# A change to a kernel

A Trainium2 kernel in raw Bass. Each change is traced through the code before it is run; then its result is given, and at the end why.

## The inputs

From the reference program:

~~~python
D_MODEL = 1024
BATCH = 1
SEQ = 256
DEPTH = 2
N_A_LAYERS = DEPTH // 2
N_B_LAYERS = DEPTH - N_A_LAYERS
HEAD_DIM = 64
RWKV_HEADS = D_MODEL // HEAD_DIM
DECAY_LORA = 64
AAA_LORA = 64
GATE_LORA = 160
ATTN_HEADS = D_MODEL // HEAD_DIM
KV_HEADS = 4
GROUP = ATTN_HEADS // KV_HEADS
WINDOW = 128
BLOCK = 128
D_FF = 2816
CONV_WIDTH = 3
RMS_EPS = 1e-6
GN_EPS = 64e-5
NEG_INF = -1e30
N_MIXERS = 2
CHUNK = 128
GMLP_WIDTH = 2 * D_MODEL
GMLP_GROUPS = 8
GMLP_GROUP_DIM = GMLP_WIDTH // GMLP_GROUPS
FOX_HEAD_DIM = 64
FOX_HEADS = D_MODEL // FOX_HEAD_DIM
FOX_WIDTH = FOX_HEADS * FOX_HEAD_DIM
Q_BLOCK = 128
D_FF_2 = 4 * D_MODEL
N_GMLP = (DEPTH + 1) // 2
N_FOX = DEPTH // 2
LN_EPS = 1e-5
_drawn_inputs = setup_inputs
def setup_inputs(seed=0):
    out = dict(first_inputs(seed))
    for name, value in second_inputs(seed + 1).items():
        if name != "x":
            out[name + "_2"] = value
    return out
def setup_inputs(seed=0):
    import zlib
    import numpy as np
    out = dict(_drawn_inputs(seed))
    spreads = {}
    factors = {'w_decay1': 8.0,
     'w_decay2': 8.0,
     'sinks': 5.565,
     'conv_b': 3.408,
     'gmlp_ln_g_2': 8.0,
     'gmlp_ln_b_2': 8.0,
     'fox_q_g_2': 30.947,
     'fox_k_g_2': 33.54,
     'mix_norm_g_2': 5.824,
     'mlp_norm_g_2': 3.805}
    for name, (base, spread) in spreads.items():
        noise = np.random.default_rng([zlib.crc32(name.encode()), seed]).standard_normal(out[name].shape)
        drawn = base * np.exp(spread * noise) if base else spread * noise
        out[name] = __import__('jax').numpy.asarray(drawn.astype(out[name].dtype))
    for name, factor in factors.items():
        out[name] = (out[name] * factor).astype(out[name].dtype)
    return out
~~~

## The kernel

This version passes the check below. Parts that the changes do not touch are left out, as marked.

~~~python
from contextlib import ExitStack
import concourse.bass as bass
from concourse import mybir
ACT = mybir.ActivationFunctionType
ALU = mybir.AluOpType
F32 = mybir.dt.float32
F32R = mybir.dt.float32r
AXX = mybir.AxisListType.X
P = 128
T = 256
NT = T // P
D = 1024
NF = D // P
H = 16
HD = 64
# ... lines 16 to 23 left out
V_NORM, V_MU, V_KVG, V_FQ, V_FK = 0, 64, 200, 208, 209
V_W0, V_A0, V_KK, V_KA, V_RK, V_MIX, V_MLP = 128, 136, 144, 152, 160, 168, 184
V_CW, V_CB, V_SPARE = 256, 520, 608
S_R, S_K, S_A, S_W, S_H, S_X, S_MA, S_MB = 0, 2048, 4096, 6144, 8192, 10248, 12296, 14344
# ... lines 28 to 30 left out
AT_S, AT_PT, AT_ST = 12288, 13440, 14208
# ... lines 32 to 35 left out
def weight_stream(A):
    slots, at = [], {}
    def u(w, c):
        return ("U", w, c)
# ... lines 40 to 42 left out
        at[name] = len(slots)
# ... lines 44 to 62 left out
        w, wd = A["w_up"][l], A["w_down"][l]
        phase(f"ffn{l}", skewed([[u(w, 256 * p), u(w, FF1 + 256 * p)] for p in range(NP1)],
                                [d(wd, 256 * p) for p in range(NP1)]))
    ffn(0)
    phase("kvd", [("DK", A["w_kv"], 512 * g) for g in range(2)])
    phase("q", [u(A["w_q"][0], 256 * q) for q in range(4)])
    phase("ao", [d(A["w_o_attn"][0], 256 * q) for q in range(4)])
    ffn(1)
    gin = A["gmlp_w_in_2"][0]
    phase("gv", [d(gin, 256 * q, 2048 + 1024 * h) for h in range(2) for q in range(4)])
    phase("gu", [u(gin, 256 * p) for p in range(NPG)])
    phase("gd", [d(A["gmlp_w_out_2"][0], 256 * p) for p in range(NPG)])
    def mlp(l):
        phase(f"mlp{l}", skewed([[u(A["mlp_w1_2"][l], 256 * p)] for p in range(NP2)],
                                [d(A["mlp_w2_2"][l], 256 * p) for p in range(NP2)]))
    mlp(0)
    fin = A["fox_w_in_2"][0]
    phase("fk", [d(fin, 256 * q, 1024) for q in range(4)])
    phase("fq", [d(fin, 256 * q) for q in range(4)])
    phase("fg", [d(fin, 256 * q, 3072) for q in range(4)])
    phase("fv", [d(fin, 256 * q, 2048) for q in range(4)])
    phase("fo", [d(A["fox_w_out_2"][0], 256 * q) for q in range(4)])
    mlp(1)
    return slots, at
def core_stages():
    def prepare(n):
        both = [0, 1]
        def st(name, gs=both):
            return [(name, n, g) for g in gs]
        return (st("sb") + st("ad") + st("sk", [0]) + st("a2") + st("sk", [1]) + st("tok") +
                [x for g in both for x in st("x1", [g]) + st("a4", [g])] +
                [x for g in both for x in st("x2", [g]) + st("a8", [g])] + st("rv") + st("yk") +
# ... lines 95 to 112 stand in the diff
    special = [n for n, s in enumerate(slots) if s[0] in ("L1A", "L1G", "L2", "G2")]
    def unit0(n):
        return 2 * (n - sum(s < n for s in special))
    unit_slot = [(n, j) for n in range(len(slots)) if n not in special for j in range(2)]
    stages = core_stages()
    stage_no = {s: k for k, s in enumerate(stages)}
    with ExitStack() as ctx:
        def sb(name, shape, dt=F32):
            return ctx.enter_context(nc.sbuf_tensor(name, shape, dt))
        def sem(name):
            return ctx.enter_context(nc.semaphore(name))
        x_sb = sb("x_sb", [P, NT, D])
        xs = sb("xs", [P, NT, D])
        raw = sb("raw", [P, RAW, 2048])
        uhi = sb("uhi", [P, RING, 1024], F32R)
        ulo = sb("ulo", [P, RING, 1024], F32R)
        xn_hi = sb("xn_hi", [P, NF, T], F32R)
        xn_lo = sb("xn_lo", [P, NF, T], F32R)
        xm_hi = sb("xm_hi", [P, NF, T], F32R)
        xm_lo = sb("xm_lo", [P, NF, T], F32R)
        sc_ = sb("scratch", [P, SCRATCH])
        gb = sb("gb", [P, 3, D])
        vec = sb("vec", [P, 640])
        ident = sb("ident", [P, P])
        ones = sb("ones", [P, P])
        bones = sb("bones", [P, P])
        causal = sb("causal", [P, P])
        tm = sb("tm", [P, 5, HD])
        stat = sb("stat", [P, 48])
        epsc = sb("epsc", [P, 4])
        lh = sb("lh", [P, T])
        tg = sb("tg", [P, 2, T])
        sm = sb("sm", [P, 128])
        ps = ctx.enter_context(nc.psum_tensor("ps", [P, 4096], F32))
        def S(off, n=2048):
            return sc_[:, off:off + n]
        def bank(b, n=512, off=0):
            return ps[:, 512 * b + off:512 * b + off + n]
        def acc(tok, half=None, base=0):
# ... lines 152 to 166 left out
        eS = sm[:, 80:104].rearrange("p (f c) -> p f c", c=3)
        omka = sm[:, 104:112]
        fqs = stat[:, 40:41]
        YG = S(S_R).rearrange("p (n c) -> p n c", c=D)
        S0 = S(S_W, 512).rearrange("p (f i) -> p f i", i=HD)
        def by_head(ap):
            return ap.rearrange("p (h i) -> p h i", i=HD)
        def by_pair(ap):
            return ap.rearrange("p (j u i) -> p j u i", u=2, i=HD)
        CORE_SLOT = {"Ad": 0, "A4": 0, "Xn": 0, "AdT": 1, "A4T": 1, "L": 1, "A2": 2, "A8": 2, "LT": 2,
                     "A2T": 3, "A8I": 3, "L2T": 3, "X": 4, "Z1": 4, "AoT": 5, "Z": 6}
        def core_buf(g, name):
            s = CORE_SLOT[name]
            return by_head(raw[:, (at["v"] + 2 * g + s // 4) % RAW, 512 * (s % 4):512 * (s % 4) + 512])
        def core_keys():
            return gb[:, 0:2, :].rearrange("p g (h k t) -> p g h k t", k=2, t=HD)
        def ra_view(u, jt, c):
            v = sc_[64 * u:64 * u + 64, 0:16384].rearrange("p (a b) -> p a b", b=8192)
            return v[:, :, T * jt + c.start:T * jt + c.stop]
        def core_kept(n, g, name):
            if n:
                v = f3(S(S_A if name == "ArbT" else S_K))[:, 4 * g:4 * g + 4, 0:P]
                return v.rearrange("p j (u t) -> p j u t", t=HD)
            r = S(S_W + 512 * (g + 1), 512) if name == "TT" else                 raw[:, (at["v"] + 2 * g + 1) % RAW, 1536:2048]
            return r.rearrange("p (j u t) -> p j u t", u=2, t=HD)
        def core_u(n):
            return S(S_X + 1024 * n, 1024)
        def core_tok(n, k):
            return S(S_X + 2048 + 2048 * n + 1024 * k, 1024)
        CORE_MM = {"ad": (("AdT", None),), "a2": (("AdT", "Ad"), ("Ad", "AdT")), "x1": (("A2", "X"),),
                   "a4": (("A2T", "A2"), ("A2", "A2T")), "x2": (("A4", "X"),), "a8": (("A4T", "A4"),),
                   "x3": (("A8", "X"),), "xn": (("X", "A8I"),), "l": (("Xn", "AoT"), ("AoT", "Xn")),
                   "l2": (("L", "LT"),), "z1": (("LT", "Z"),), "z2": (("L2T", "Z1"),)}
        CORE_NEED = {"ad": ["sb"], "a2": ["ad"], "x1": ["a2"], "a4": ["a2"], "x2": ["a4", "x1"], "a8": ["a4"],
                     "x3": ["a8", "x2"], "xn": ["x2"], "l": ["xn"], "l2": ["l"], "z1": ["l", "x3"],
                     "z2": ["l2", "z1"], "rv": ["sk"], "yk": ["sk"]}
        CORE_BANKS = {"sb": 2, "sk": 2, "a2": 2, "a4": 2, "l": 2, "tok": 2, "rs": 2, "y": 0, "ys": 0, "yk": 0}
# ... lines 204 to 209 stand in the diff
                turn += 1
                ring_total[b] += 1
                ring_bank[k].append(b)
                ring_use[k].append(ring_total[b])
        head_cols = xs[:, 0, 0:P].rearrange("p (f h) -> p f h", h=H)
        head_rows = xs[0:H, 1, :].rearrange("p (f c) -> p f c", c=P)
        def swa_kz(g, u):
            return S(W_KZ).rearrange("p (g u t) -> p g u t", u=2, t=T)[:, g, u, :]
        def fox_z(off):
            return S(off, 4096).rearrange("p (f u t) -> p f u t", u=2, t=T)
        def att_P(h):
            return S(AT_S + 384 * (h % 3), 384)
        def att_PT(h):
            return S(AT_PT + 384 * (h % 2), 384)
        def hid(buf, k):
            return buf[:, 2 * k:2 * k + 2, :]
        def ffn_buf(q):
            return 2 if q == NP1 - 1 else q % 2
        landed = [sem(f"landed{i}") for i in range(RAW)]
        hi_done = sem("hi_done")
        lo_done = sem("lo_done")
        unit_done = sem("unit_done")
        x_in = [sem(f"x_in{n}") for n in range(NT)]
        gains_in = sem("gains_in")
        consts_in = sem("consts_in")
        gb_in = [sem(f"gb_in{i}") for i in range(3)]
        built = sem("built")
        heads_built = sem("heads_built")
        pool_step = sem("pool_step")
        vec_ps = sem("vec_ps")
        vec_done = sem("vec_done")
        x_ready = sem("x_ready")
# ... lines 242 to 275 left out
        core_ps = sem("core_ps")
        moved = [sem(f"moved{b}") for b in range(4)]
# ... lines 278 to 341 left out
        def kind(n):
            return "D" if slots[n][0] in ("D", "DK") else "U"
# ... lines 344 to 375 left out
        def mm(o, l, r, start, stop):
            return nc.tensor.matmul(o, l, r, start=start, stop=stop, skip_group_check=True)
        def u_unit(pe, m, o, mhi, mlo, i=None, first_split=None, split_done=xlo_done):
            u = 0 if i is None else 12 * i
            pe.wait_ge(lo_done, u + m + 1)
            for k in range(NF):
# ... lines 382 to 384 left out
                mm(o, wh, mhi[:, k, :], k == 0, False)
                mm(o, wh, mlo[:, k, :], False, False)
                last = mm(o, wl, mhi[:, k, :], False, k == NF - 1)
            return last.then_inc(unit_done, 1)
        def d_unit(pe, m, lhi, llo, first, final, i=None, base=0):
# ... lines 390 to 392 left out
            for tok in range(NT):
                t = slice(P * tok, P * tok + P)
                for half in range(2):
                    c = slice(512 * half, 512 * half + 512)
                    mm(acc(tok, half, base), lhi[:, t], wh[:, c], first, False)
                    mm(acc(tok, half, base), lhi[:, t], wl[:, c], False, False)
                for half in range(2):
                    c = slice(512 * half, 512 * half + 512)
                    last = mm(acc(tok, half, base), llo[:, t], wh[:, c], False, final)
            return last.then_inc(unit_done, 1)
        def d_last_pair(pe, m, lhi, llo, base=0):
            for tok in range(NT):
                t = slice(P * tok, P * tok + P)
                for j in range(2):
# ... lines 407 to 409 left out
                    for half in range(2):
                        c = slice(512 * half, 512 * half + 512)
                        mm(acc(tok, half, base), lhi[:, j, t], wh[:, c], False, False)
                        mm(acc(tok, half, base), lhi[:, j, t], wl[:, c], False, False)
                    for half in range(2):
                        c = slice(512 * half, 512 * half + 512)
                        last = mm(acc(tok, half, base), llo[:, j, t], wh[:, c], False, j == 1)
# ... lines 417 to 432 left out
        def _(sp):
            for n in range(NT):
                sp.dma_start(x_sb[:, n, :], A["x"][0][P * n:P * n + P, :]).then_inc(x_in[n], 16)
            def load(n, i=None):
                s = slots[n]
                if n >= RAW:
# ... lines 439 to 443 left out
                    if at["v"] <= o < at["v"] + 4:
                        sp.wait_ge(core_ps, len(stages))
# ... lines 446 to 450 left out
                if s[0] == "U":
# ... lines 452 to 502 left out
        def _(pool):
            steps = [0]
            def step(ins):
                steps[0] += 1
                ins.then_inc(pool_step, 1)
                pool.wait_ge(pool_step, steps[0])
# ... lines 509 to 554 left out
            for h in range(2):
                r = slice(64 * h, 64 * h + 64)
# ... lines 557 to 564 left out
            def row(dst, src, s):
                n = src.shape[-1]
                pool.dma_start(dst, src.to_broadcast([P, n])).then_inc(s, 16)
            g = A["norm_g"]
            pool.wait_ge(core_ps, stage_no[("yk", 1, 1)] + 1)
# ... lines 570 to 585 left out
            pool.dma_start(S(AT_SINK, H), A["sinks"][0:1, :].to_broadcast([P, H])).then_inc(aux_in, 16)
# ... lines 587 to 590 left out
            pool.dma_start(S(G_BS, 1024), A["gmlp_b_s_2"].rearrange("a g t -> a (g t)").to_broadcast([P, 1024]))\
                .then_inc(aux_in, 16)
            pool.dma_start(S(G_LG, 2048), A["gmlp_ln_g_2"][0:1, :].to_broadcast([P, 2048])).then_inc(aux_in, 16)
            pool.dma_start(S(G_LB, 2048), A["gmlp_ln_b_2"][0:1, :].to_broadcast([P, 2048])).then_inc(aux_in, 16)
# ... lines 595 to 622 left out
        def _(pe):
# ... lines 624 to 657 left out
            def head_sums(sq, b):
                for f in range(NF):
                    last = mm(bank(b, T)[0:H, :], head_cols[:, f, :], sq[:, f, :], f == 0, f == NF - 1)
                last.then_inc(fsum_ps, 1)
            def spread(row, b0, done):
                for b in range(4):
                    for t in range(2):
                        last = mm(bank(b0 + b, T, T * t), head_rows[:, 2 * b + t, :], row, True, True)
# ... lines 666 to 674 left out
            for j in range(2):
                for k in range(NF):
                    pe.wait_ge(lmix_done, NF * j + k + 1)
                    last = mm(bank(j, T)[64 * j:64 * j + 64, :], l1a[:, 128 * k + 64 * j:128 * k + 64 * j + 64],
# ... lines 679 to 685 left out
            for j in range(2):
                pe.wait_ge(lora_done, j + 1)
                for q in range(4):
                    pe.wait_ge(proj_done, 4 + 4 * j + q - 3)
                    for t in range(2):
                        f = 2 * q + t
                        hj = slice(64 * j, 64 * j + 64)
                        last = mm(bank(4 + q, T, T * t), l2[hj, P * f:P * f + P], lh[hj, :], True, True)
# ... lines 694 to 697 left out
            for c0, c1 in ((0, 128), (128, 160)):
                for k in range(NF):
                    last = mm(bank(2 + c0 // 128, T)[0:c1 - c0, :], l1g[:, 160 * k + c0:160 * k + c1],
# ... lines 701 to 707 left out
            def before_v(k):
# ... lines 709 to 711 left out
                if k == 3:
                    pe.wait_ge(krecip_done, 1)
                    spread(k_norm, 4, core_ps)
            d_gemm(pe, "v", xn_hi, xn_lo, before=before_v)
            pe.wait_ge(rk_done, 1)
            pe.wait_ge(moved[0], 1)
            rk = f3(S(S_W))
            for tok in range(NT):
                for f in range(NF):
                    last = mm(bank(4, 2, 16 * tok + 2 * f), rk[:, f, P * tok:P * tok + P], rks[:, f, :], True, True)
            last.then_inc(core_ps, 1)
            pe.wait_ge(ops_done, 1)
            pe.wait_ge(v_done, 2)
            def wait_moved(stage):
                k = stage_no[stage]
                for b, use in zip(ring_bank[k], ring_use[k]):
                    pe.wait_ge(moved[b], use)
            rt, kt_, bt, at_ = (f3(S(q)) for q in (S_R, S_K, S_A, S_H))
            a8_stages = [st for st in stages if st[0] == "a8"]
            def core(name, i, g):
                k = stage_no[(name, i, g)]
                for b, use in zip(ring_bank[k], ring_use[k]):
                    if use > 1:
                        pe.wait_ge(moved[b], use - 1)
                o = [bank(4 + b) for b in ring_bank[k]]
                halves = [slice(0, 64), slice(64, 128)]
                if name in CORE_NEED:
                    for r in CORE_NEED[name]:
                        wait_moved((r, i, g))
                if name in ("sb", "sk"):
                    for j in range(4):
                        jt = 4 * g + j
                        for h in range(2):
                            for u in range(2):
                                hh, c = (h + u) % 2, slice(128 * i + 64 * ((h + u) % 2), 128 * i + 64 * ((h + u) % 2) + 64)
                                last = mm(o[u][halves[hh], 128 * j:128 * j + 128],
                                          (bt if name == "sb" else kt_)[halves[u], jt, c], ra_view(u, jt, c), True, True)
                elif name in CORE_MM:
                    if name == "xn":
                        pe.wait_ge(a8i_done, a8_stages.index(("a8", i, g)) + 1)
                    for e in range(8):
                        for n, (l, r) in enumerate(CORE_MM[name]):
                            for hh in halves:
                                rhs = ident[hh, hh] if r is None else core_buf(g, r)[hh, e, :]
                                last = mm(o[n][hh, HD * e:HD * e + HD], core_buf(g, l)[hh, e, :], rhs, True, True)
                elif name in ("rv", "yk"):
                    for e in range(8):
                        head = 8 * g + e
                        for hh in halves:
                            oo = o[0][hh, HD * e:HD * e + HD] if name == "rv" else                                 bank(2 * i + e % 2)[hh, HD * (head // 2):HD * (head // 2) + HD]
                            last = mm(oo, core_keys()[hh, g, e, int(name == "rv"), :],
                                      xs[hh, i, HD * head:HD * head + HD], name == "rv" or head < 2,
                                      name == "rv")
                elif name == "tok":
                    for q in range(2):
                        for j in range(4):
                            last = nc.tensor.transpose(o[q][:, P * j:P * j + P],
                                                       (bt, kt_)[g][:, 4 * q + j, P * i:P * i + P], ident[:, :])
# ... lines 770 to 800 stand in the diff
                                V, U = xs[hh, n, hc], core_u(n)[hh, hc]
                                if name == "y":
                                    oo = bank(2 * n + u)[hh, HD * j:HD * j + HD]
# ... lines 804 to 811 stand in the diff
            pe.wait_ge(landed[special[3] % RAW], landed_at(special[3]))
            for b in range(4):
                pe.wait_ge(moved[b], ring_total[b])
            g2 = raw[:, special[3] % RAW, :]
            for tok in range(NT):
                for half in range(2):
                    o = bank(4 + 2 * tok + half)
                    mm(o, tg0[:, P * tok:P * tok + P], g2[:, 512 * half:512 * half + 512], True, False)
                    last = mm(o, tg1[0:32, P * tok:P * tok + P], g2[0:32, 1024 + 512 * half:1536 + 512 * half],
                              False, True)
                last.then_inc(gate_ps, 1)
            pe.wait_ge(y_done, 2)
            transposes(1, YG)
            def before_o(k):
                pe.wait_ge(xlo_done, 8 if k == NF - 2 else k + 1)
            d_gemm(pe, "o", xn_hi, xn_lo, base=4, by_token=True, before=before_o)
            def conv_ffn(l, split):
                m0, HP0 = unit0(at[f"ffn{l}"]), l * NP1
                def up(p, i=None):
                    k = 0 if i is None else 2 * i
                    m = m0 if p == 0 else m0 + 4 + 6 * (p - 1) if p < NP1 - 1 else m0 + 6 * NP1 - 10
                    for part in range(2):
                        if p >= 2:
                            pe.wait_ge(tap_done, 2 * k + 2 * (HP0 + p) - 3 + part)
                        for j in range(2):
                            u_unit(pe, m + 2 * part + j, bank(4 + 2 * (p % 2) + part, T, T * j),
                                   xn_hi, xn_lo, i, split if p == 0 and part == 0 and j == 0 else None)
                def down(q, i=None):
                    pe.wait_ge(hlo_done, (0 if i is None else 2 * i) + HP0 + q + 1)
                    m = m0 + 8 + 6 * q if q < NP1 - 3 else m0 + 6 * (NP1 - 1) + 2 * (q - NP1 + 3)
                    b = ffn_buf(q)
                    if q == NP1 - 1:
                        d_last_pair(pe, m, hid(xm_hi, b), hid(xm_lo, b))
# ... lines 845 to 865 left out
            for e in range(4):
# ... lines 867 to 869 left out
                for j in range(2):
                    k = 2 * e + j
                    for tok in range(NT):
                        t, o = slice(P * tok, P * tok + P), bank(4 + tok)
                        mm(o, xm_hi[:, k, t], wh[:, j, :], k == 0, False)
                        mm(o, xm_hi[:, k, t], wl[:, j, :], False, False)
                        last = mm(o, xm_lo[:, k, t], wh[:, j, :], False, k == NF - 1)
# ... lines 877 to 888 left out
            def attention(a, name, q, k, v):
# ... lines 890 to 899 left out
                for h in range(H + 3):
                    if h < H:
# ... lines 902 to 905 left out
                        mm(o[:, 0:128], qh[:, 0:128], kh[:, 0:128], True, True)
                        mm(o[:, 128:384], qh[:, 128:256], kh, True, True).then_inc(att_ps, 1)
# ... lines 908 to 916 left out
                    if h >= 3:
# ... lines 918 to 920 left out
                        mm(bank(o, 64, oc), pt[:, 0:128], v(0, g), True, True)
                        mm(bank(o + 1, 64, oc), pt[:, 128:256], v(0, g), True, False)
                        mm(bank(o + 1, 64, oc), pt[:, 256:384], v(1, g), False, True).then_inc(att_o, 1)
# ... lines 924 to 963 left out
            def spatial(p):
# ... lines 965 to 969 left out
                for j in range(2):
                    for n in range(NT):
                        last = mm(o[:, T * j + P * n:T * j + P * n + P], vg[:, n, (2 * p + j) * P:(2 * p + j + 1) * P],
# ... lines 973 to 1030 left out
            def forget_logits():
# ... lines 1032 to 1035 left out
                for k in range(NF):
                    last = mm(o, wf[:, k, :], f3(S(F_V))[:, k, :], k == 0, k == NF - 1)
# ... lines 1038 to 1073 left out
        def _(act):
# ... lines 1075 to 1080 left out
            def step(ins):
                steps[0] += 1
                ins.then_inc(act_step, 1)
                act.wait_ge(act_step, steps[0])
            A_ = nc.scalar.activation
# ... lines 1086 to 1091 left out
            def rms(n, tok):
                A_(xs[:, tok, :], x_sb[:, tok, :], ACT.Square, accum_out=stat[:, tok:tok + 1]).then_inc(sq_done, 1)
                act.wait_ge(sq_done, NT * n + tok + 1)
                A_(stat[:, 2 + tok:3 + tok], stat[:, tok:tok + 1], ACT.Sqrt, bias=epsc[:, 0:1], scale=1.0 / D)\
                    .then_inc(rms_done, 1)
            def out_rms(k, tok, base):
                n = NT * (NT * k + tok)
                s0, s1, s2 = (stat[:, c + tok:c + tok + 1] for c in (8, 28, 30))
                A_(S(1024 * tok, 512), acc(tok, 0, base), ACT.Square, scale=D ** -0.5, accum_out=s0).then_inc(hsq_done, 1)
# ... lines 1101 to 1103 left out
                A_(S(1024 * tok + 512, 512), acc(tok, 1, base), ACT.Square, scale=D ** -0.5, accum_out=s2)\
# ... lines 1105 to 1122 left out
            def split_x(s, e, g, dst=xn_hi):
                for b in range(4):
# ... lines 1125 to 1127 left out
                    for f in range(2):
                        src = bank(b, T, T * f)
                        sc = 1.0 if g is None else col(g + 2 * b + f)
                        A_(dst[:, 2 * b + f, :], src, ACT.Copy, scale=sc).then_inc(xhi_done, 1)
            def proj(name, dst, pairs=4, scale=1.0, func=ACT.Copy, between=None, squares=None,
                     square_cols=None, after=None):
                m0 = unit0(at[name])
                for q in range(pairs):
# ... lines 1136 to 1138 left out
                    last = A_(dst[:, 2 * q:2 * q + 2, :], o, func, scale=scale)
                    if square_cols is not None:
                        for t in range(2):
                            last = A_(squares[:, 2 * q + t, :], o[:, t, :], ACT.Square,
                                      scale=col(square_cols + 2 * q + t))
# ... lines 1144 to 1161 left out
            for b in range(4):
                act.wait_ge(tr_done, b + 1)
                for f in range(2):
                    A_(hT[:, 2 * b + f, 1:T + 1], bank(b, T, T * f), ACT.Copy,
                       scale=col(V_NORM + 2 * b + f)).then_inc(hT_done, 1)
# ... lines 1167 to 1193 left out
            def decays():
                act.wait_ge(dd_done, 1)
                A_(S(S_X), S(S_MA), ACT.Exp, scale=-KAPPA)
                A_(eS, eS, ACT.Exp, scale=-KAPPA)
                act.wait_ge(dd_done, 2)
                A_(S(S_MB), S(S_MB), ACT.Exp, scale=-KAPPA)
            def decays_back():
                step(A_(S(S_MA), S(S_MA), ACT.Exp, scale=KAPPA))
                act.sem_inc(ee_done, 1)
            def key_scale():
                act.wait_ge(proj_done, 12)
                for f in range(NF):
                    last = A_(f3(S(S_W))[:, f, :], f3(S(S_A))[:, f, :], ACT.Identity, scale=col(V_KA + f),
# ... lines 1207 to 1216 left out
            act.wait_ge(core_ps, 5)
            A_(sm[:, 16:48], bank(4, 32), ACT.Copy).then_inc(moved[0], 1)
# ... lines 1219 to 1221 left out
            for k, (name, i, g) in enumerate(stages):
                if name not in (*core_act, "rv", "tok", "u"):
                    continue
                act.wait_ge(core_ps, k + 1)
                for q, b in enumerate(ring_bank[k]):
                    o = bank(4 + b)
                    if name in core_act:
                        ins = A_(core_buf(g, core_act[name][q]), by_head(o), ACT.Copy)
                    elif name == "rv":
                        ins = A_(core_u(i)[:, 512 * g:512 * g + 512], o, ACT.Copy)
                    elif name == "tok":
                        ins = A_(core_tok(i, g)[:, 512 * q:512 * q + 512], o, ACT.Copy)
                    else:
                        hh = slice(64 * (i % 2), 64 * (i % 2) + 64)
                        ins = A_(core_u(i // 2)[hh, 512 * g:512 * g + 512], o[hh, :], ACT.Copy)
                    ins.then_inc(moved[b], 1)
            for c in range(NT):
# ... lines 1239 to 1241 left out
                A_(stat[:, 32:48], stat[:, 16:32], ACT.Sqrt, bias=epsc[:, 1:2], scale=1.0 / HD)\
# ... lines 1243 to 1247 left out
            def conv_ffn(l):
                m0, HP0 = unit0(at[f"ffn{l}"]), l * NP1
                caf = [S(C_A, 512).rearrange("p (f t) -> p f t", t=T), S(C_B, 512).rearrange("p (f t) -> p f t", t=T)]
                def taps(q, i=None):
# ... lines 1252 to 1254 left out
                    for part in range(2):
                        for t in range(2):
                            k = part * 22 + 2 * q + t
                            w = vec[:, bass.ds(V_CW + (3 * l + 2) * 44 + k + c, 1)]
                            last = A_(caf[part][:, t, :], bank(4 + 2 * (q % 2) + part, T, T * t), ACT.Copy, scale=w)
# ... lines 1260 to 1302 left out
            for tok in range(NT):
                k_tok = bank(4 + tok, 256).rearrange("p (g c) -> p g c", c=HD)
                A_(kdup[:, tok, :, :, :], k_tok.unsqueeze(2).to_broadcast([P, 4, 2, HD]), ACT.Copy)\
# ... lines 1306 to 1314 left out
            proj("q", f3(S(W_Q)), scale=SCALE, between=swa_keys)
            warm(ACT.Exp)
            def attention(a, name, fox):
                N0, m0 = 16 * a, unit0(at[name])
                st = S(AT_ST, 160).rearrange("p (h k) -> p h k", k=10)
# ... lines 1320 to 1324 left out
                for h in range(H):
                    act.wait_ge(att_nm, N0 + h + 1)
                    pt = att_P(h)
                    if not fox:
                        A_(st[:, h, 8:10], st[:, h, 2:4], ACT.Exp, bias=S(AT_SINK, H)[:, h:h + 1])
                    A_(pt[:, 0:128], pt[:, 0:128], ACT.Exp, bias=st[:, h, 2:3], accum_out=st[:, h, 4:5])
                    A_(pt[:, 128:384], pt[:, 128:384], ACT.Exp, bias=st[:, h, 3:4],
                       accum_out=st[:, h, 5:6]).then_inc(att_exp, 1)
# ... lines 1333 to 1361 left out
            A_(stat[:, 24:26], stat[:, 22:24], ACT.Sqrt, bias=epsc[:, 2:3], scale=1.0 / 2048).then_inc(gstd_done, 1)
# ... lines 1363 to 1416 left out
            def head_rms(which):
                act.wait_ge(fss_done, 2 * which + 2)
                o = 64 * which
                A_(sm[:, o + 32:o + 64], sm[:, o:o + 32], ACT.Sqrt, bias=epsc[:, 0:1], scale=1.0 / HD)\
                    .then_inc(frms_done, 1)
            def head_half(which, b0, dst, g):
                for b in range(4):
                    act.wait_ge(ft_ps, 4 * which + b + 1)
                    A_(fox_z(dst)[0:64, 2 * b:2 * b + 2, 0, :], f3(bank(b0 + b))[0:64], ACT.Copy, scale=g[0:64, :])\
# ... lines 1426 to 1445 left out
            step(A_(t1, t1, ACT.Exp, scale=-1.0))
# ... lines 1447 to 1463 left out
        def _(dve):
# ... lines 1465 to 1470 left out
            def step(ins):
                steps[0] += 1
                ins.then_inc(dve_step, 1)
                dve.wait_ge(dve_step, steps[0])
                return ins
            TT, TS, STT = nc.vector.tensor_tensor, nc.vector.tensor_scalar, nc.vector.scalar_tensor_tensor
# ... lines 1477 to 1484 left out
            def norm(n, nxt_units=None):
                for tok in range(NT):
                    dve.wait_ge(rms_done, NT * n + tok + 1)
                    step(nc.vector.reciprocal(stat[:, 4 + tok:5 + tok], stat[:, 2 + tok:3 + tok]))
                    for c in ((slice(0, D),), (slice(0, D // 2), slice(D // 2, D)))[tok]:
# ... lines 1490 to 1501 left out
            def out_norm(n, nxt_units, k, row, loads, base=0):
                dve.wait_ge(gb_in[row], 16 * loads)
                for tok, (s, v) in enumerate(((tok_ps, n), (unit_done, nxt_units))):
# ... lines 1505 to 1510 left out
                    STT(x_sb[:, tok, :], xs[:, tok, :], stat[:, 12 + tok:13 + tok], x_sb[:, tok, :], ALU.mult, ALU.add)\
                        .then_inc((x_tok, x_ready)[tok], 1)
            def add_out(n, nxt_units, base=0):
                for tok, (s, v) in enumerate(((tok_ps, n), (unit_done, nxt_units))):
                    dve.wait_ge(s, v)
                    TT(x_sb[:, tok, :], x_sb[:, tok, :], acc(tok, base=base), ALU.add)\
# ... lines 1517 to 1528 left out
            def mix(k, dst, done=None):
                for f in range(NF):
                    last = STT(f3(S(dst))[:, f, :], f3(S(S_X))[:, f, :], col(V_MU + 8 * k + f), hT[:, f, 1:T + 1],
                               ALU.mult, ALU.add)
# ... lines 1533 to 1565 left out
            TS(omka, vec[:, V_KA:V_KA + 8], -1.0, 1.0, ALU.mult, ALU.add)
# ... lines 1567 to 1570 left out
            for k in range(4 * NF):
                last = nc.vector.tensor_tensor_scan(G4[:, k, :], ones[:, 0:HD], S(S_W)[:, HD * k:HD * k + HD], 0.0,
                                                    ALU.mult, ALU.add)
# ... lines 1574 to 1577 left out
            step(TT(eS, gend[:, :, 0:3], gmid[:, :, 0:3], ALU.subtract))
            TT(eS, eS, gmid[:, :, 1:4], ALU.add)
# ... lines 1580 to 1582 left out
            TT(S(S_MA).rearrange("p (k t) -> p k t", t=HD), G4,
               sm[:, 48:80].unsqueeze(2).to_broadcast([P, 4 * NF, HD]), ALU.subtract).then_inc(dd_done, 1)
# ... lines 1585 to 1606 left out
            dve.wait_ge(core_ps, 4)
            for q in range(4):
                kk = f3(S(S_H))[:, 2 * q:2 * q + 2, :]
                TT(kk, kk, f3(bank(4 + q)), ALU.mult).then_inc(moved[q], 1)
            for q in range(4):
                dve.wait_ge(moved[q], 1)
# ... lines 1613 to 1617 left out
            upto(26)
            dve.wait_ge(ops_done, 1)
            def heads8(mask):
                return tm[:, mask:mask + 1, :].to_broadcast([P, 4, HD])
            def half_heads(ap, u):
                return ap.rearrange("p (j u) t -> p j u t", u=2)[:, :, u, :]
            for k, (name, i, g) in enumerate(stages):
                if name not in ("sb", "sk", "x1", "x2", "a8", "x3", "z1", "z2", "rs", "st"):
                    continue
                if name != "a8":
                    dve.wait_ge(core_ps, k + 1)
                o = [bank(4 + b) for b in ring_bank[k]]
                if name == "a8":
                    dve.wait_ge(moved[ring_bank[k][0]], ring_use[k][0])
                    TT(core_buf(g, "A8I"), core_buf(g, "A8"), tm[:, 4:5, :].to_broadcast([P, 8, HD]), ALU.add)\
                        .then_inc(a8i_done, 1)
                    continue
                if name in ("sb", "sk"):
                    for u in range(2):
                        v = o[u].rearrange("p (j k t) -> p j k t", k=2, t=HD)
                        if name == "sk":
                            dst = core_keys()[:, g].rearrange("p (j u) k t -> p j u k t", u=2)[:, :, u]
                            ins = TT(dst, v, tm[:, 0:2, :].unsqueeze(1).to_broadcast([P, 4, 2, HD]), ALU.mult)
                        else:
                            last = TT(half_heads(core_buf(g, "AdT"), u), v[:, :, 1, :], heads8(2), ALU.mult)
                            if u == 1:
                                step(last)
                                TT(core_buf(g, "X"), core_buf(g, "AdT"), tm[:, 4:5, :].to_broadcast([P, 8, HD]), ALU.add)
                            TT(half_heads(core_buf(g, "AoT"), u), v[:, :, 1, :], heads8(3), ALU.mult)
                            ins = TT(core_kept(i, g, "ArbT")[:, :, u, :], v[:, :, 0, :], heads8(0),
                                     ALU.mult)
                        ins.then_inc(moved[ring_bank[k][u]], 1)
# ... lines 1650 to 1667 stand in the diff
                    if dst is None:
                        ins = TT(core_kept(i, g, "TT"), core_buf(g, a).rearrange("p (j u) t -> p j u t", u=2),
                                 o[0].rearrange("p (j u t) -> p j u t", u=2, t=HD), ALU.add)
                    else:
                        ins = TT(core_buf(g, dst), core_buf(g, a), o8, ALU.add)
                ins.then_inc(moved[ring_bank[k][0]], 1)
            def h16(ap):
                return ap.rearrange("p (h i) -> p h i", i=HD)
            def b16(ap):
                return ap.unsqueeze(2).to_broadcast([P, H, HD])
            dve.wait_ge(core_ps, len(stages))
            dve.wait_ge(gb_in[1], 16)
            dve.wait_ge(gb_in[2], 16)
            for c in range(NT):
                yk, t_, yg = S(S_K, 1024), S(S_A, 1024), YG[:, c, :]
                y_ps = acc(c).rearrange("p (u j i) -> p j u i", u=2, i=HD)
                pairs = stat[:, 16:32].rearrange("p (j u) -> p j u", u=2)
                step(nc.vector.tensor_reduce(pairs, y_ps, AXX, ALU.add))
                step(TS(stat[:, 16:32], stat[:, 16:32], 1.0 / HD, None, ALU.mult))
                TT(by_pair(yk), y_ps, pairs.unsqueeze(3).to_broadcast([P, 8, 2, HD]), ALU.subtract).then_inc(yc_done, 1)
                dve.wait_ge(ysq_done, c + 1)
                nc.vector.tensor_reduce(stat[:, 16:32], h16(t_), AXX, ALU.add).then_inc(yvar_done, 1)
                dve.wait_ge(ystd_done, c + 1)
                step(nc.vector.reciprocal(stat[:, 16:32], stat[:, 32:48]))
                step(TT(h16(yk), h16(yk), b16(stat[:, 16:32]), ALU.mult))
                step(TT(yk, yk, gb[:, 1, :], ALU.mult))
                TT(yk, yk, gb[:, 2, :], ALU.add)
                step(TT(h16(t_), h16(xs[:, c, :]), b16(bon[:, c, :]), ALU.mult))
                step(TT(yk, yk, t_, ALU.add))
                dve.wait_ge(gate_ps, c + 1)
                step(TT(yg, yk, ps[:, 2048 + 1024 * c:3072 + 1024 * c], ALU.mult))
                dve.sem_inc(y_done, 1)
# ... lines 1700 to 1704 left out
            def conv_ffn(l):
                m0, HP0 = unit0(at[f"ffn{l}"]), l * NP1
                c_ = [S(C_A, 512).rearrange("p (f t) -> p f t", t=T), S(C_B, 512).rearrange("p (f t) -> p f t", t=T)]
                def taps(q, i=None):
                    k, c = (0, 0) if i is None else (2 * i, 4 * i)
                    for back in (1, 2):
                        for part in range(2):
                            dve.wait_ge(tap_mid if back == 1 else tap_one,
                                        2 * k + 2 * (HP0 + q) + 1 + part)
                            for t in range(2):
                                n = part * 22 + 2 * q + t
                                w = vec[:, bass.ds(V_CW + (3 * l + 2 - back) * 44 + n + c, 1)]
                                o = c_[part][:, t, back:T]
                                last = STT(o, bank(4 + 2 * (q % 2) + part, T, T * t)[:, 0:T - back], w, o,
                                           ALU.mult, ALU.add)
                            last.then_inc(tap_one if back == 1 else tap_done, 1)
                def prod(q, i=None):
# ... lines 1722 to 1724 left out
                    for t in range(2):
                        last = STT(S(C_H + T * t, T), c_[1][:, t, :],
                                   vec[:, bass.ds(V_CB + 44 * l + 22 + 2 * q + t + c, 1)], S(C_G + T * t, T),
                                   ALU.add, ALU.mult)
# ... lines 1729 to 1764 left out
            def attention(a, name, fox):
                N0, m0 = 16 * a, unit0(at[name])
                st = S(AT_ST, 160).rearrange("p (h k) -> p h k", k=10)
                mask = S(AT_MASK, 384)
                def normalise(s):
                    dve.wait_ge(att_exp, N0 + 8 * s + 8)
                    dve.wait_ge(att_o, N0 + 8 * s + 8)
                    hs, cs = st[:, 8 * s:8 * s + 8, :], slice(512 * s, 512 * s + 512)
                    if not fox:
                        step(TT(hs[:, :, 4:6], hs[:, :, 4:6], hs[:, :, 8:10], ALU.add))
                    step(nc.vector.reciprocal(hs[:, :, 6:8], hs[:, :, 4:6]))
                    for n in range(NT):
                        last = TT(xs[:, n, cs].rearrange("p (h i) -> p h i", i=HD),
                                  bank(2 * s + n).rearrange("p (h i) -> p h i", i=HD),
                                  hs[:, :, 6 + n:7 + n].to_broadcast([P, 8, HD]), ALU.mult)
# ... lines 1780 to 1790 left out
                for h in range(H + 2):
                    if h < H:
# ... lines 1793 to 1797 left out
                        for b, (c0, c1) in enumerate(((0, 128), (128, 384))):
                            last = nc.vector.tensor_tensor_reduce(pt[:, c0:c1], o[:, c0:c1], mask[:, c0:c1], 1.0, -3e38,
                                                                  ALU.add, ALU.max, st[:, h, b:b + 1])
                        step(last)
                        if fox:
                            TS(st[:, h, 2:4], st[:, h, 0:2], -1.0, None, ALU.mult).then_inc(att_nm, 1)
                        else:
                            TS(st[:, h, 2:4], st[:, h, 0:2], S(AT_SINK, H)[:, h:h + 1], -1.0, ALU.max, ALU.mult)\
# ... lines 1806 to 1835 left out
            for b in range(2):
                last = TT(S(G_W + 512 * b, 512).rearrange("p (g t) -> p g t", t=P),
                          bank(6 + b).rearrange("p (g t) -> p g t", t=P),
                          causal[:, :].unsqueeze(1).to_broadcast([P, 4, P]), ALU.mult)
# ... lines 1840 to 1842 left out
            step(TT(stat[:, 20:22], sums[:, :, 0], sums[:, :, 1], ALU.add))
# ... lines 1844 to 1847 left out
            for tok in range(NT):
                upto(mu_ + 4 + tok)
                dve.wait_ge(gsq_done, tok + 1)
                STT(vg[:, tok, :], vg[:, tok, :], stat[:, 20 + tok:21 + tok], S(G_LG, 2048), ALU.add, ALU.mult)\
# ... lines 1852 to 1854 left out
            for tok in range(NT):
                upto(mu_ + 6 + tok)
                dve.wait_ge(gc_done, tok + 1)
                STT(vg[:, tok, :], vg[:, tok, :], stat[:, 26 + tok:27 + tok], S(G_LB, 2048), ALU.mult, ALU.add)\
                    .then_inc(vln_done, 1)
            upto(md + 1)
            def gate(q):
# ... lines 1862 to 1865 left out
                step(TT(S(C_A, 512).rearrange("p (k t) -> p k t", t=P), bank(q % 4).rearrange("p (k t) -> p k t", t=P),
                        S(G_BS + P * q, P).unsqueeze(1).to_broadcast([P, 4, P]), ALU.add))
# ... lines 1868 to 1906 left out
            TT(S(F_V), xn_hi[:, :, :].bitcast(F32).rearrange("p f t -> p (f t)"),
               xn_lo[:, :, :].bitcast(F32).rearrange("p f t -> p (f t)"), ALU.add).then_inc(xsum_done, 1)
            step(TS(fqs, vec[:, V_FQ:V_FQ + 1], SCALE, None, ALU.mult))
            mk, mq, mg, mv, mo = (unit0(at[n]) for n in ("fk", "fq", "fg", "fv", "fo"))
            def head_norms(which):
                for tok in range(NT):
                    dve.wait_ge(fsq_done, 2 * which + tok + 1)
                    o = 64 * which + 16 * tok
                    nc.vector.tensor_reduce(sm[:, o:o + 16], h16(S(F_V + D * tok, D)), AXX, ALU.add)\
# ... lines 1916 to 1944 left out
            step(TT(z, z, t1, ALU.add))
            nc.vector.tensor_tensor_scan(S(F_CUM, T)[0:H, :], ones[0:H, 0:1].to_broadcast([H, T]), z, 0.0,
                                         ALU.mult, ALU.add).then_inc(cum_done, 1)
# ... lines 1948 to 1979 left out
~~~

## The check

Each version is built for the chip and then run in the instruction-level simulator with its race detector on. The run must end, and the outputs must be finite and agree with the reference within bounds. A version can fail by a data race, a semaphore race, a deadlock, NaN or inf, wrong values, a read of memory that it has not written, or a refusal by the build. The simulator fills memory that was never written with NaN and refuses most reads of bytes that still belong to an earlier tile.

## Change 1, to the kernel above

~~~diff
--- before.py
+++ after.py
@@ -95,18 +95,27 @@
                 [x for g in both for x in st("x3", [g]) + st("xn", [g])] + st("l") +
                 [x for g in both for x in st("l2", [g]) + st("z1", [g])] + st("z2"))
     def advance(c):
-        first = [("rs", c, 0), ("ys", c, 0)] if c else []
-        return [first, [("u", c, 0), ("u", c, 1)], [("y", c, 0)] + ([("st", c, 0)] if c < 3 else [])]
-    stages = [("kn", q, 0) for q in range(4)] + [("bonus", 0, 0)] + prepare(0)
+        def both(name):
+            return [(name, c, 0), (name, c, 1)]
+        state = [st for g in (0, 1) for st in (("sv", c, g), ("st", c, g))]
+        return [both("rs") + both("ys") if c else [], both("u"), state + both("y")]
+    first = prepare(0)
+    stages = [("kn", q, 0) for q in range(4)] + [("bonus", 0, 0)] + first
     ahead = [part for c in (0, 1) for part in advance(c) if part]
     rest = prepare(1)
+    take = 2
     while rest:
-        stages += rest[:5]
-        rest = rest[5:]
+        stages += rest[:take]
+        rest = rest[take:]
+        take = 5
         if ahead:
             stages += ahead.pop(0)
-    for part in ahead + advance(2) + advance(3):
+    for part in ahead:
         stages += part
+    def eight(name, c):
+        return [(name, c, 0), (name, c, 1)]
+    stages += eight("rs", 2) + eight("sv", 2) + eight("u", 2) + eight("ys", 2) + eight("st", 2) + [("y", 2, 0)]
+    stages += eight("rs", 3) + eight("ys", 3) + eight("u", 3) + [("y", 2, 1)] + eight("y", 3)
     return stages
 def build(nc, A, out):
     slots, at = weight_stream(A)
@@ -204,6 +213,10 @@
         ring_bank, ring_use, ring_total = {}, {}, [0] * 4
         turn = 0
         for k, st in enumerate(stages):
+            if st[0] == "st":
+                n = stage_no[("sv", st[1], st[2])]
+                ring_bank[k], ring_use[k] = ring_bank[n], ring_use[n]
+                continue
             ring_bank[k], ring_use[k] = [], []
             for _ in range(CORE_BANKS.get(st[0], 1)):
                 b = turn % 4
@@ -770,31 +783,33 @@
                 else:
                     n, hh, c = i // 2, halves[i % 2], slice(64 * i, 64 * i + 64)
                     if name in ("rs", "ys"):
-                        wait_moved(("st", i - 1, 0))
+                        wait_moved(("st", i - 1, g))
                         if name == "rs":
-                            for q in range(2):
-                                wait_moved(("rv", n, q))
+                            wait_moved(("rv", n, g))
                         else:
                             pe.wait_ge(core_ps, stage_no[("yk", n, 1)] + 1)
-                        for j in range(8):
+                        for j in range(4 * g, 4 * g + 4):
                             for u in range(2):
                                 oo = o[u] if name == "rs" else bank(2 * n + u)
                                 last = mm(oo[hh, HD * j:HD * j + HD], (at_ if name == "rs" else rt)[halves[u], j, c],
                                           S0[halves[u], j, :], name == "rs", name == "rs")
                     elif name == "u":
                         wait_moved(("z2", n, g))
-                        wait_moved(("rs", i, 0) if i else ("rv", n, g))
+                        wait_moved(("rs", i, g) if i else ("rv", n, g))
                         for e in range(8):
                             head = 8 * g + e
                             last = mm(o[0][hh, HD * e:HD * e + HD], core_kept(n, g, "TT")[hh, e // 2, e % 2, :],
                                       by_head(core_u(n))[hh, head, :], True, True)
                     else:
-                        for q in range(2):
-                            wait_moved(("u", i, q))
-                            wait_moved(("tok" if name == "st" else "sb", n, q))
+                        if name != "sv":
+                            wait_moved(("u", i, g))
+                        else:
+                            for q in range(2):
+                                wait_moved(("tok", n, q))
                         if name == "y":
-                            pe.wait_ge(core_ps, stage_no[("ys", i, 0) if i else ("yk", n, 1)] + 1)
-                        for j in range(8):
+                            wait_moved(("sb", n, g))
+                            pe.wait_ge(core_ps, stage_no[("ys", i, 1) if i else ("yk", n, 1)] + 1)
+                        for j in range(4 * g, 4 * g + 4):
                             for u in range(2):
                                 head = 2 * j + u
                                 hc = slice(HD * head, HD * head + HD)
@@ -804,8 +819,10 @@
                                     last = mm(oo, core_kept(n, j // 4, "ArbT")[hh, j % 4, u, :], U, False, True)
                                 else:
                                     oo = o[0][halves[u], HD * j:HD * j + HD]
-                                    mm(oo, core_tok(n, 1)[hh, hc], V, True, False)
-                                    last = mm(oo, core_tok(n, 0)[hh, hc], U, False, True)
+                                    if name == "sv":
+                                        last = mm(oo, core_tok(n, 1)[hh, hc], V, j == 4 * g, False)
+                                    else:
+                                        last = mm(oo, core_tok(n, 0)[hh, hc], U, False, True)
                 last.then_inc(core_ps, 1)
             for st in stages[5:]:
                 core(*st)
@@ -1650,18 +1667,20 @@
                     continue
                 if name == "rs":
                     hh = slice(64 * (i % 2), 64 * (i % 2) + 64)
+                    js = slice(4 * g, 4 * g + 4)
                     for u in range(2):
-                        r = by_pair(core_u(i // 2))[hh, :, u, :]
-                        TT(r, r, by_head(o[u])[hh], ALU.add).then_inc(moved[ring_bank[k][u]], 1)
+                        r = by_pair(core_u(i // 2))[hh, js, u, :]
+                        TT(r, r, by_head(o[u])[hh, js], ALU.add).then_inc(moved[ring_bank[k][u]], 1)
                     continue
                 o8 = by_head(o[0])
                 if name == "st":
-                    scale = eS[:, :, i:i + 1].to_broadcast([P, 8, HD])
+                    js = slice(4 * g, 4 * g + 4)
+                    scale = eS[:, js, i:i + 1].to_broadcast([P, 4, HD])
                     if i == 0:
-                        ins = TT(S0, o8, scale, ALU.mult)
+                        ins = TT(S0[:, js], o8[:, js], scale, ALU.mult)
                     else:
-                        step(TT(S0, o8, S0, ALU.add))
-                        ins = TT(S0, S0, scale, ALU.mult)
+                        step(TT(S0[:, js], o8[:, js], S0[:, js], ALU.add))
+                        ins = TT(S0[:, js], S0[:, js], scale, ALU.mult)
                 else:
                     dst, a = {"x1": ("X", "X"), "x2": ("X", "X"), "x3": ("Z", "X"), "z1": ("Z1", "Z"),
                               "z2": (None, "Z1")}[name]
~~~

### Trace

1. Hunks in order.
 - `advance` and stage order: `rs`, `ys`, `u`, `st`, `y` become two stages each (g = 0, 1). A new `sv` appears. The first slice of `prepare(1)` has 2 stages, and chunks 2 and 3 are laid out by hand.
 - Ring allocation: `st` takes no bank of its own and copies `ring_bank`/`ring_use` from `sv`.
 - PE `core`: waits become per g, j runs over `4*g..4*g+3`, and the state product splits into `sv` (V term) and `st` (U term), with start only at `j == 4 * g`.
 - DVE: `rs` and `st` work on `js = slice(4*g, 4*g+4)` of `core_u`, `S0`, `eS` and PSUM.

2. Stage order. `ahead` holds five parts: u(0); sv,st(0,0), sv,st(0,1), y(0,0), y(0,1); rs+ys(1); u(1); state+y(1). The first trip takes `rest[:2]` = sb(1,0), sb(1,1), then u(0,0), u(0,1). Later trips take 5. Any leftover part goes through `for part in ahead`. Chunk 2 is then rs, sv, u, ys, st, y(2,0), and chunk 3 is rs, ys, u, y(2,1), y(3,0), y(3,1). `st` exists only for c = 0, 1, 2, which fits the three columns of `eS`. Every (c, g) of `y` occurs once. The first five stages are unchanged, so the literal `core_ps` waits 4 and 5 still hold.

3. Does the ring deadlock now that a bank is held from `sv` to `st`? A stage waits `moved[b] >= use - 1`, so a stage between them that takes the same bank would wait on a later `st`. In the `ahead` parts `sv` and `st` are adjacent. In chunk 2, with turn t at the first `sv`: sv(2,0) takes t, sv(2,1) t+1, u(2,0) t+2, u(2,1) t+3 (mod 4), ys takes 0 banks, and st reuses t and t+1. Exactly four banks are taken. rs(3,0) then takes t, t+1 and waits for the moves of `st`, which are already issued. No cycle.

4. Do the counts agree? `sv` adds one to `ring_total`, `st` adds none. On DVE `sv` is absent from the name list and `st` increments `moved` once; ACT handles neither. So one move per use, and the closing `pe.wait_ge(moved[b], ring_total[b])` is reachable. Each of `sv` and `st` ends in `last.then_inc(core_ps, 1)`, so `core_ps` still equals k+1 after stage k. Could two engines' increments of one `moved[b]` meet the same wait out of order? Use U+1 of a bank starts only after `moved[b] >= U`, so increments are serial. Closed.

5. PSUM bits for `sv`/`st`. For g = 1, j = 4: u = 0 writes partitions 0–63, columns 256–319 with start; u = 1 writes 64–127 with start. Per the Trainium skill's PSUM page, a first matmul clears the whole 2 KiB bank over the quadrants it writes, and later unflagged matmuls overwrite where the bit is clear. So j = 5, 6, 7 overwrite, and their columns differ. `st` then adds onto set bits. The start at u = 1 touches only quadrants 2, 3 and leaves u = 0 intact. No other start hits the bank before `st`, by step 3. DVE reads only `o8[:, js]`, columns 256–511, all written. The sum equals the former pair.

6. Operands of `sv`. It reads `core_tok(n, 1)` and waits for both `tok` stages; V in `xs` is covered by the earlier `v_done`. `st` reads `core_tok(n, 0)` with no `tok` wait of its own, but it sits behind `sv` on PE, whose loop over q waited for tok(n,0) as well. `st` waits for u(i,g), which wrote `core_u` columns 512g..512g+511, heads 8g..8g+7, and j in 4g..4g+3 gives those same heads.

7. `rs` and `u`. rs(i,g) waits st(i-1,g), writer of `S0[:, js]`, and rv(n,g). It fills `o[u][hh, 64j]` for four j, and DVE reads `by_head(o[u])[hh, js]`, the same columns. It updates `by_pair(core_u)[hh, js, u, :]`, heads 8g..8g+7. u(i,g) waits for both `moved` banks of rs(i,g). While DVE updates g = 1, PE may read g = 0 for u(i,0): columns 512–1023 against 0–511, disjoint. rs(i,0) and rs(i,1) occupy four different banks, so no shared bank is read and written.

8. Can `st` overwrite `S0` while `ys` still reads it? Chunk 2 moves ys behind u, yet ys(2,0), ys(2,1) precede st(2,0). DVE's `st` waits `core_ps >= k+1`, and the skill's TensorE page says matmuls complete in program order, so ys(2) has finished. In chunk 1 ys also precedes `state`. The two DVE operations on `S0` for i > 0 keep `step` between them. ys(3,g) waits st(2,g) before reading its half.

9. Banks 0–3 across row tiles. `ys` contracts over `halves[u]`, `y` over `hh`, both into bank 2n+u, partitions hh; the skill warns about different row tiles in one bank at once. `y` waits `core_ps` for ys(i,1), the last of the two, or yk(n,1) when i = 0; `ys` waits for yk(n,1). Both ys halves use the same row tile per bank. y(2,1), issued after u(3), writes partitions 0–63 while ys(3) and y(3) write 64–127: different quadrants. All use start False onto the `yk` groups, whose start was at head < 2.

10. y(2,1) after u(3): is its U overwritten? It reads `core_u(1)[0:64]`, while rs(3) and u(3) write partitions 64–127. Safe. Its narrowed waits, u(2,1) and sb(1,1), cover `ArbT` of group 1, since `j // 4` equals g. The last reader on DVE waits `core_ps >= len(stages)`.

11. Early sb(1,*) before u(0): it writes `ArbT` for n = 1 into `S_A` columns 0:128 of each head pair, the old `bt` of token block 0. Its readers, sb(0) and tok(0,0), are earlier on PE than sb(1,g), and DVE waits for that stage's `core_ps`. `TT` and `ArbT` for n = 0 lie in `S_W` and in raw slot 7, which no `CORE_SLOT` entry (0–6) uses.

12. Forecast: the riskiest access is the partial state left in a ring bank from `sv` to `st` across chunk 2. It is closed by the copied `ring_bank`/`ring_use` with four banks exactly, and by `j == 4 * g` as the sole start per quadrant pair. No fault was found in the printed lines; a pass is expected.

Verdict before the run: it passes the check (chance of passing: 91 in 100).

### Result

The version passed the check. It also gave the right result on a Trainium2 chip.

## Why change 1 passed

A near version failed with a data race:

~~~text
PsumBankConflict: PSUM bank conflict (core 0): PE WRITE(ps) and the earlier PE WRITE(ps) both use PSUM bank 3, partitions 0-31, and nothing orders them: the earlier instruction is PE instruction #2053 and engine PE is only synchronized with PE instructions through #2045. PSUM collision: two Tensor Engine matmuls from different row tiles (stationary operands at SBUF partitions 64 and 0, tiling mode 64x64) write the same PSUM bank quadrant (partitions 0-63 and 0-63) without ordering. The PE array runs different row tiles of one tiling mode concurrently; on trn2 this is NRT error 1004 (PSUM_COLLISION) at 4 or more fp32 columns per matmul and silently wrong sums at 1-2 columns.
[cut]
~~~

From that version to this one:

~~~diff
--- before.py
+++ after.py
@@ -809,5 +809,5 @@
                         if name == "y":
                             wait_moved(("sb", n, g))
-                            pe.wait_ge(core_ps, stage_no[("ys", i, g) if i else ("yk", n, 1)] + 1)
+                            pe.wait_ge(core_ps, stage_no[("ys", i, 1) if i else ("yk", n, 1)] + 1)
                         for j in range(4 * g, 4 * g + 4):
                             for u in range(2):
~~~

The likeliest break is `y` adding onto `ys` in one PSUM bank. `ys` contracts over `halves[u]` and `y` over `hh`, yet both write `bank(2 * n + u)[hh, ...]`. For i = 2, u = 1 that is bank 3, partitions 0-63, with `ys` weights at partition 64 and `y` weights at 0: two row tiles. The rule comes from the message and the Trainium skill: different row tiles of one tiling mode need ordering before writing one bank quadrant.

The line that holds is `stage_no[("ys", i, 1) if i else ("yk", n, 1)] + 1`. The last `ys` stage must finish before either `y` half starts.

The near version waited for `("ys", i, g)`, so `y(2,0)` waited only for `ys(2,0)`. But `ys(2,1)` writes bank 3 too, at other columns. The message gives bank 3, weights at 64 and 0, and synchronization through #2045 with #2053 loose. The gap of eight equals the 4 x 2 matmuls of `ys(2,1)`, so #2053 is likely its last; the message does not name the stages.

Chunks 1 and 3 issue `u` after `ys`, so the wait on `u(i,g)` already implies both `ys` halves. Chunk 2 puts `u` before `ys`, and nothing else covers it. No chip run of the near version is shown.

The trace in hindsight. The forecast was right. Step 9 decided it: it set the row tiles of `ys` and `y` side by side and found that `y` waits for "ys(i,1), the last of the two". It did not show why only chunk 2 needs that wait: there `u(2,g)` precedes `ys`, so the wait on `u` covers no `ys`. Step 12 ranked the `sv` to `st` ring bank as riskiest, while the near failure sat at step 9's line. Step 1 is false on one point: `u` was already two stages per chunk before the diff, so only `rs`, `ys`, `st` and `y` became two; no later step rests on it. Step 6 rests on `v_done`, whose increment is in left-out lines. The passing run fits steps 3 to 5, the held bank and the single start per half.

To carry over. Check too whether a reordered stage, like `u` before `ys` here, used to supply that order.
